# A change to a kernel

A Trainium2 kernel in Tile for eight cores. Each change is traced through the code before it is run; then its result is given, and at the end why.

## The inputs

From the reference program:

~~~python
D_MODEL = 2048
BATCH = 1
SEQ = 256
DEPTH = 2
N_A_LAYERS = DEPTH // 2
N_B_LAYERS = DEPTH - N_A_LAYERS
GDN_HEADS = 16
GDN_DK = 128
GDN_DV = 128
GDN_QK_WIDTH = GDN_HEADS * GDN_DK
GDN_V_WIDTH = GDN_HEADS * GDN_DV
GDN_CONV_CH = 2 * GDN_QK_WIDTH + GDN_V_WIDTH
GDN_PROJ = GDN_CONV_CH + GDN_V_WIDTH + 2 * GDN_HEADS
CONV_WIDTH = 4
CHUNK = 64
GDN_EPS = 1e-6
DIFF_HEADS = 16
DIFF_DK = D_MODEL // DIFF_HEADS // 2
DIFF_DV = 2 * DIFF_DK
DIFF_Q_WIDTH = 2 * DIFF_HEADS * DIFF_DK
DIFF_V_WIDTH = DIFF_HEADS * DIFF_DV
Q_BLOCK = 128
SUBLN_EPS = 1e-5
D_FF = 4 * D_MODEL
ALPHA = (2 * DEPTH) ** 0.25
BETA = (8 * DEPTH) ** -0.25
LN_EPS = 1e-5
kernel_name = "yoco_gdn_diffattn_hybrid"
_drawn_inputs = setup_float32
def setup_float32(seed: int = 0) -> dict:
    key = jax.random.key(0)
    ks = jax.random.split(key, 16)
    nrm = lambda k, shape, scale: jax.random.normal(k, shape, jnp.float32) * scale
    x = nrm(ks[0], (BATCH, SEQ, D_MODEL), 1.0)
    gdn_w_in = nrm(ks[1], (N_A_LAYERS, D_MODEL, GDN_PROJ), D_MODEL ** -0.5)
    gdn_conv_w = nrm(ks[2], (N_A_LAYERS, CONV_WIDTH, GDN_CONV_CH), CONV_WIDTH ** -0.5)
    gdn_a_log = jnp.log(jax.random.uniform(ks[3], (N_A_LAYERS, GDN_HEADS), jnp.float32, 1.0, 16.0))
    dt = jnp.exp(jax.random.uniform(ks[4], (N_A_LAYERS, GDN_HEADS), jnp.float32, math.log(1e-3), math.log(1e-1)))
    gdn_dt_bias = dt + jnp.log(-jnp.expm1(-dt))
    gdn_norm_w = 1.0 + nrm(ks[5], (N_A_LAYERS, GDN_DV), 0.02)
    gdn_w_out = nrm(ks[6], (N_A_LAYERS, GDN_V_WIDTH, D_MODEL), GDN_V_WIDTH ** -0.5 * BETA)
    diff_w_q = nrm(ks[7], (N_B_LAYERS, D_MODEL, DIFF_Q_WIDTH), D_MODEL ** -0.5)
    diff_lambda = nrm(ks[8], (N_B_LAYERS, 4, DIFF_DK), 0.1)
    diff_subln_w = 1.0 + nrm(ks[9], (N_B_LAYERS, DIFF_DV), 0.02)
    diff_w_o = nrm(ks[10], (N_B_LAYERS, DIFF_V_WIDTH, D_MODEL), DIFF_V_WIDTH ** -0.5 * BETA)
    shared_w_kv = nrm(ks[11], (D_MODEL, DIFF_Q_WIDTH + DIFF_V_WIDTH), D_MODEL ** -0.5)
    mlp_w_up = nrm(ks[12], (DEPTH, D_MODEL, D_FF), D_MODEL ** -0.5)
    mlp_w_down = nrm(ks[13], (DEPTH, D_FF, D_MODEL), D_FF ** -0.5 * BETA)
    ln_g = 1.0 + nrm(ks[14], (DEPTH, 2, D_MODEL), 0.02)
    ln_b = nrm(ks[15], (DEPTH, 2, D_MODEL), 0.02)
    return {"x": x, "gdn_w_in": gdn_w_in, "gdn_conv_w": gdn_conv_w, "gdn_a_log": gdn_a_log,
            "gdn_dt_bias": gdn_dt_bias, "gdn_norm_w": gdn_norm_w, "gdn_w_out": gdn_w_out,
            "diff_w_q": diff_w_q, "diff_lambda": diff_lambda, "diff_subln_w": diff_subln_w,
            "diff_w_o": diff_w_o, "shared_w_kv": shared_w_kv, "mlp_w_up": mlp_w_up,
            "mlp_w_down": mlp_w_down, "ln_g": ln_g, "ln_b": ln_b}
def setup_float32(seed=0):
    import zlib
    import numpy as np
    out = dict(_drawn_inputs(seed))
    spreads = {}
    factors = {'gdn_norm_w': 8.0, 'diff_subln_w': 21.499}
    for name, (base, spread) in spreads.items():
        noise = np.random.default_rng([zlib.crc32(name.encode()), seed]).standard_normal(out[name].shape)
        drawn = base * np.exp(spread * noise) if base else spread * noise
        out[name] = __import__('jax').numpy.asarray(drawn.astype(out[name].dtype))
    for name, factor in factors.items():
        out[name] = (out[name] * factor).astype(out[name].dtype)
    return out
def setup_inputs():
    return {k: jnp.asarray(v).astype(jnp.bfloat16) for k, v in setup_float32(0).items()}
~~~

## The kernel

This version passes the check below. Parts that the changes do not touch are left out, as marked.

~~~python
import math
import ml_dtypes
import numpy as np
import concourse.bass as bass
from concourse import mybir
BF = mybir.dt.bfloat16
F32 = mybir.dt.float32
ACT = mybir.ActivationFunctionType
ALU = mybir.AluOpType
AX = mybir.AxisListType
P = 128
KT = 16
ALPHA = 4.0 ** 0.25
LN_EPS = 1e-5
GDN_EPS = 1e-6
SUBLN_EPS = 1e-5
LAMBDA_INIT = 0.8 - 0.6 * math.exp(-0.3)
ALL = ("core_a", "core_b", "hbm")
GROUPS = [list(range(8))]
def input_shard_spec():
    return {
        "gdn_w_out": (None, None, ALL),
        "diff_w_q": (None, None, ALL),
        "diff_w_o": (None, None, ALL),
        "mlp_w_up": (None, None, ALL),
        "mlp_w_down": (None, ALL, None),
        "ln_g": (None, None, ALL),
        "ln_b": (None, None, ALL),
        "gdn_a_log": (None, ALL),
        "gdn_dt_bias": (None, ALL),
    }
def _constants():
# ... lines 33 to 38 left out
    triu = (i[:, None] <= i[None, :]).astype(np.float32)
    ident = np.eye(P, dtype=np.float32)
    neg = np.where(i[None, :] <= i[:, None], 0.0, -1e30).astype(np.float32)
    bf = np.concatenate([lv.reshape(P, 7 * P), triu, ident, neg], axis=1).astype(ml_dtypes.bfloat16)
    f32 = np.concatenate([triu, ident], axis=1).astype(np.float32)
    return bf, f32
def kernel(tc, ins, outs):
# ... lines 46 to 49 left out
    cf_d = nc.inline_tensor(cf_np, name="cf_table")
    from contextlib import ExitStack
    ET = mybir.EngineType
    SYNC = mybir.DependencyInfo(mybir.DependencyClass.Sync, mybir.DependencyReason.DATA)
    with ExitStack() as st:
# ... lines 55 to 60 left out
        gp = gst.enter_context(tc.sbuf_pool(name="gdn", bufs=1))
        def mm_tile(dt=F32, cols=512):
            return pmm.tile([P, cols], dt, name="mm")
        def sm_tile(dt=F32, cols=512):
            return psm.tile([P, cols], dt, name="sm")
        hist = []
        def load(eng, o, i, keep=8):
            ins_ = eng.dma_start(out=o, in_=i)
            if keep and len(hist) >= keep:
                tc.add_manual_dep(ins_.ins, hist[-keep].ins.name, SYNC, reason="bounded prefetch")
            hist.append(ins_)
        ones_f = const.tile([P, P], F32, name="ones_f")
        nc.vector.memset(ones_f[:], 1.0)
        warm = const.tile([P, 1], F32, name="warm")
        nc.scalar.activation(warm[:], ones_f[:, 0:1], ACT.Softplus)
        cbf = const.tile([P, 10 * P], BF, name="cbf")
        identt = const.tile([P, P], BF, name="identt")
        nc.scalar.dma_start(out=identt[:], in_=cbf_d[:, 8 * P:9 * P])
        ident = identt[:]
        pidv = nc.scalar.partition_id()
        xinb = wpool.tile([P, 4096], BF, name="w")
        xin = [xinb[:, h * 2048:(h + 1) * 2048] for h in range(2)]
        for h in range(2):
            for q in range(2):
                load(nc.sync, xin[h][:, q * 1024:(q + 1) * 1024], ins["x"][0, h * P:(h + 1) * P, q * 1024:(q + 1) * 1024])
        pid_sp = nc.sync.partition_id()
        cwn = const.tile([4, 3, 256], BF, name="cwn")
        nc.sync.dma_start(
            out=cwn[:],
            in_=ins["gdn_conv_w"][0].rearrange("j (s c) -> j s c", s=3)[:, :, bass.ds(pid_sp * 256, 256)])
        w_in = ins["gdn_w_in"][0]
        pidd = nc.vector.partition_id()
        cf = const.tile([P, 2 * P], F32, name="cf")
        nc.gpsimd.dma_start(out=cf[:], in_=cf_d[:, :])
        alog = const.tile([P, 2], BF, name="alog")
        dtb = const.tile([P, 2], BF, name="dtb")
        nc.gpsimd.dma_start(out=alog[:], in_=ins["gdn_a_log"][0, :].partition_broadcast(P))
        nc.gpsimd.dma_start(out=dtb[:], in_=ins["gdn_dt_bias"][0, :].partition_broadcast(P))
        nw = const.tile([P, P], BF, name="nw")
        sw = const.tile([P, P], BF, name="sw")
        lp = const.tile([P, 4, 64], BF, name="lp")
        lnn = const.tile([8, 256], BF, name="lnn")
        def late_loads():
            nc.gpsimd.dma_start(out=nw[:], in_=ins["gdn_norm_w"][0, :].partition_broadcast(P))
            nc.gpsimd.dma_start(out=sw[:], in_=ins["diff_subln_w"][0, :].partition_broadcast(P))
            nc.gpsimd.dma_start(
                out=lp[:].rearrange("p a b -> p (a b)"),
                in_=ins["diff_lambda"][0].rearrange("a b -> (a b)").partition_broadcast(P))
            nc.gpsimd.dma_start(out=lnn[0:4, :], in_=ins["ln_g"].rearrange("l s c -> (l s) c"))
            nc.gpsimd.dma_start(out=lnn[4:8, :], in_=ins["ln_b"].rearrange("l s c -> (l s) c"))
        lvmask = cbf[:, 0:7 * P].rearrange("p (l c) -> p l c", l=7)
        triu_b = cbf[:, 7 * P:8 * P]
# ... lines 113 to 115 left out
        onesD = const.tile([P, 1], BF, name="onesD")
        nc.vector.memset(onesD[:], 1.0 / 2048.0)
        nhalf = const.tile([P, 4], F32, name="nhalf")
        nc.vector.memset(nhalf[:], -0.5)
        epst = const.tile([P, 2], F32, name="epst")
        nc.vector.memset(epst[:, 0:1], 0.0)
        nc.vector.memset(epst[:, 1:2], LN_EPS / 8.0)
        def load_cols(src, c0, dyn, chunks=4, kt=KT, keep=2, eng=nc.sync):
            t = wpool.tile([P, 4096], BF, name="w")
            v = t[:].rearrange("p (k c) -> p k c", k=kt)
            ncol = 4096 // kt
            s = src[:, bass.ds((pidv if eng is nc.scalar else pid_sp) * ncol + c0, ncol)] if dyn else src[:, c0:c0 + ncol]
            s = s.rearrange("(k p) c -> p k c", p=P)
            step = kt // chunks
            for i in range(chunks):
                load(eng, v[:, i * step:(i + 1) * step, :], s[:, i * step:(i + 1) * step, :], keep)
            return v
        w_k = load_cols(w_in, 2048, True, keep=8, eng=nc.scalar)
        wabn = const.tile([P, KT, 32], BF, name="wabn")
        nc.scalar.dma_start(out=wabn[:], in_=w_in[:, 8192:8224].rearrange("(k p) c -> p k c", p=P))
        w_q = load_cols(w_in, 0, True, keep=8)
        nc.sync.dma_start(out=cbf[:], in_=cbf_d[:, :])
        w_v, w_z = [load_cols(w_in, 2048 * s, True, keep=8) for s in (2, 3)]
        xown_in = const.tile([P, 2, 256], BF, name="xown_in")
        nc.sync.dma_start(
            out=xown_in[:], in_=ins["x"][0, :, bass.ds(pid_sp * 256, 256)].rearrange("(h p) c -> p h c", p=P))
        gb3 = const.tile([P, 2, 256], BF, name="gb3")
# ... lines 143 to 156 left out
        for h in range(2):
            for n in names:
                if n in alias:
                    rb[n, h] = rb[alias[n], h]
                    continue
                shp, dt = ([P, 8, 2], F32) if n[0] == "s" else ([P, 8, 260 if n[0] == "x" else 256], BF)
                rb[n, h] = recv.tile(shp, dt, name=f"r_{n}{h}")
        cc = st.enter_context(tc.collective(
            replica_groups=GROUPS, shared_outs=[rb[n, h][:] for h in range(2) for n in names if n not in alias],
            sems=len(rb)))
        sem = {key: cc.sems[i] for i, key in enumerate(rb)}
        st.enter_context(tc.manual_schedule(engines={ET.PE, ET.DVE, ET.Activation, ET.Pool}))
        def send(key, src):
            cc.remote_dma_broadcast_einops(rb[key][:], src, remote_sem=sem[key], repeat="R p f -> S p R f")
        def send_a2a(key, src):
            cc.remote_dma_broadcast_einops(rb[key][:], src, remote_sem=sem[key], rearrange="R p S f -> S p R f")
        def recvd(key):
            cc.wait_inc(sem[key], 16, acquire=[rb[key][:]])
            return rb[key]
        xT = gp.tile([P, KT, 256], BF, name="xT")
        n = 0
        for h in range(2):
            for g in range(4):
                ps = mm_tile(BF, 1024)
                for q in range(4):
                    k = 4 * g + q
                    nc.tensor.transpose(ps[:, q * P:(q + 1) * P], xin[h][:, k * P:(k + 1) * P], ident)
                nc.vector.tensor_copy(xT[:, 4 * g:4 * g + 4, h * P:(h + 1) * P], ps[:, 0:512].rearrange("p (q c) -> p q c", q=4))
                n += 1
        def flat(ap):
            return ap.rearrange("p u c -> p (u c)")
        pbuf = gp.tile([P, 6, 259], BF, name="pbuf")
        nc.vector.memset(pbuf[:, :, 0:3], 0.0)
        diag = gp.tile([P, 6, 4, P], BF, name="diag")
        cw = const.tile([P, 6, 4], F32, name="cw")
        def make_diag(s, eng=nc.vector):
            for t in range(2):
                for j in range(4):
                    eng.tensor_scalar(diag[:, 2 * s + t, j, :], ident, cw[:, 2 * s + t, j:j + 1], None, op0=ALU.mult)
        def proj(s, w):
            for t in range(2):
                ps = mm_tile()
                for k in range(KT):
                    nc.tensor.matmul(ps[:, 0:256], w[:, k, t * P:(t + 1) * P], xT[:, k, :],
                                     start=(k == 0), stop=(k == KT - 1))
                    if k % 4 == 3 and k < KT - 1:
                        yield
                cp = nc.vector.tensor_copy if t else nc.scalar.copy
                cp(pbuf[:, 2 * s + t, 3:259], ps[:, 0:256])
                yield
        sl = {}
        def conv(s, split=False):
            ps = mm_tile()
            for hd in range(2):
                for h in range(2):
                    u = 2 * h + hd
                    for j in range(4):
                        nc.tensor.matmul(ps[:, u * P:(u + 1) * P], pbuf[:, 2 * s + hd, h * P + j:h * P + j + P],
                                         diag[:, 2 * s + hd, j, :], start=(j == 0), stop=(j == 3))
                if hd == 0:
                    yield
            th = gp.tile([P, 512], F32, name="th")
            nc.scalar.activation(th[:], ps[:], ACT.Tanh, scale=0.5)
            if split:
                yield
            t = gp.tile([P, 4, P], BF, name=f"sl{s}")
            nc.vector.scalar_tensor_tensor(t[:].rearrange("p u c -> p (u c)"), th[:], 1.0, ps[:], op0=ALU.add, op1=ALU.mult)
            sl[s] = t
            yield
        pk = proj(1, w_k)
        for _ in range(4):
            next(pk)
        ps = sm_tile(BF, 1024)
        for s in range(3):
            for t in range(2):
                i = 2 * s + t
                nc.tensor.transpose(ps[:, 4 * i:4 * i + 4], cwn[:, s, t * P:(t + 1) * P], ident[0:4, 0:4])
        nc.vector.tensor_copy(cw[:].rearrange("p a b -> p (a b)"), ps[:, 0:24])
        make_diag(2, nc.gpsimd)
        make_diag(1)
        for _ in pk:
            pass
        gps = sm_tile()
        for h in range(2):
            for k in range(KT):
                nc.tensor.matmul(gps[:, 32 * h:32 * h + 32], xT[:, k, h * P:(h + 1) * P], wabn[:, k, :],
                                 start=(k == 0), stop=(k == KT - 1))
        gs = gp.tile([P, 64], F32, name="gs")
        nc.vector.tensor_copy(gs[:], gps[:, 0:64])
        g4 = [P, 2, 2]
        gv = gs[:].rearrange("p (h c) -> p h c", h=2)
        av = gp.tile(g4, F32, name="av")
        nc.vector.tensor_tensor(av[:], gv[:, :, bass.ds(pidd * 2 + 16, 2)],
                                dtb[:].unsqueeze(1).to_broadcast(g4), op=ALU.add)
        bv = gp.tile(g4, F32, name="bv")
        nc.vector.tensor_copy(bv[:], gv[:, :, bass.ds(pidd * 2, 2)])
        spl = gp.tile(g4, F32, name="spl")
        nc.scalar.activation(spl[:], av[:], ACT.Softplus)
        ea = const.tile([P, 2], F32, name="ea")
        nc.scalar.activation(ea[:], alog[:], ACT.Exp)
        g = gp.tile([P, 4], F32, name="g")
        nc.vector.scalar_tensor_tensor(g[:].rearrange("p (h c) -> p h c", h=2), spl[:], -1.0,
                                       ea[:].unsqueeze(1).to_broadcast(g4), op0=ALU.mult, op1=ALU.mult)
        grow = gp.tile([P, 4, P], F32, name="grow")
        nc.vector.tensor_copy(grow[:], g[:].unsqueeze(2).to_broadcast([P, 4, P]))
        def sumsq(s, scale, eps, nm):
            ss = gp.tile([P, 4], F32, name="ss" + nm)
            junk = gp.tile([P, 4, P], BF, name="junk")
            for u in range(4):
                if u % 2:
                    nc.vector.scalar_tensor_tensor(junk[:, u, :], sl[s][:, u, :], scale, sl[s][:, u, :],
                                                   op0=ALU.mult, op1=ALU.mult, accum_out=ss[:, u:u + 1])
                else:
                    nc.scalar.activation(junk[:, u, :], sl[s][:, u, :], ACT.Square, scale=scale ** 0.5, accum_out=ss[:, u:u + 1])
            r = gp.tile([P, 4], F32, name="r" + nm)
            nc.gpsimd.tensor_scalar(r[:], ss[:], eps, None, op0=ALU.add)
            nc.gpsimd.tensor_tensor(r[:], r[:], nhalf[:, 0:4], op=ALU.pow)
            return r
        def run(gen):
            for _ in gen:
                pass
        kT = gp.tile([P, 4, 2, P], BF, name="kT")
        qn = gp.tile([P, 6, P], BF, name="qn")
        qT = gp.tile([P, 6, P], BF, name="qT")
        vb = gp.tile([P, 4, P], BF, name="vb")
        kx = gp.tile([P, 4, P], BF, name="kx")
        AT = gp.tile([P, 4, P], BF, name="AT")
        rqe = gp.tile([P, 2], F32, name="rqe")
        nwh = const.tile([P, P], BF, name="nwh")
        zw = {}
        def z_gen(h):
            zps = mm_tile()
            for k in range(KT):
                nc.tensor.matmul(zps[:, 0:256], xT[:, k, h * P:(h + 1) * P], w_z[:, k, :],
                                 start=(k == 0), stop=(k == KT - 1))
                if k % 4 == 3 and k < KT - 1:
                    yield
            zt = gp.tile([P, 256], F32, name=f"zt{h}")
            nc.scalar.activation(zt[:], zps[:, 0:256], ACT.Tanh, scale=0.5)
            yield
            nc.vector.scalar_tensor_tensor(zt[:], zt[:], 1.0, zps[:, 0:256], op0=ALU.add, op1=ALU.mult)
            zw[h] = gp.tile([P, 2, P], BF, name=f"zw{h}")
            nc.vector.tensor_tensor(zw[h][:], zt[:].rearrange("p (h c) -> p h c", h=2),
                                    nwh[:].unsqueeze(1).to_broadcast([P, 2, P]), op=ALU.mult)
        def filler():
            yield from proj(0, w_q)
            yield from proj(2, w_v)
            yield from conv(0)
            rq = sumsq(0, float(P), P * 4 * GDN_EPS, "q")
            cv = conv(2)
            next(cv)
            yield
            nc.vector.tensor_tensor(rqe[:], rq[:, 2:4], eg[:, 2:4], op=ALU.mult)
            for u in range(4):
                nc.vector.tensor_scalar(qn[:, u, :], sl[0][:, u, :], rq[:, u:u + 1], None, op0=ALU.mult)
            for d in range(2):
                nc.vector.tensor_scalar(qn[:, 4 + d, :], sl[0][:, 2 + d, :], rqe[:, d:d + 1], None, op0=ALU.mult)
            nc.gpsimd.tensor_scalar(nwh[:], nw[:], 0.5, None, op0=ALU.mult)
            yield from cv
            tp = sm_tile(BF, 1024)
            for i in range(6):
                nc.tensor.transpose(tp[:, i * P:(i + 1) * P], qn[:, i, :], ident)
            nc.vector.tensor_copy(flat(qT[:]), tp[:, 0:768])
            yield
            for u in range(4):
                nc.vector.tensor_scalar(vb[:, u, :], sl[2][:, u, :], hb[:, u:u + 1], None, op0=ALU.mult)
            zg = z_gen(0)
            next(zg)
            yield
            at_ = sm_tile()
            for u in range(4):
                nc.tensor.matmul(at_[:, u * P:(u + 1) * P], kT[:, u, 0, :], qT[:, u, :], start=True, stop=True)
            nc.vector.tensor_tensor(flat(AT[:]), at_[:], flat(mdec[:]), op=ALU.mult)
            yield
            yield from zg
            yield from z_gen(1)
        fl = filler()
        def fill(n):
            for _ in range(n):
                next(fl, None)
        ck = conv(1, True)
        next(ck)
        next(ck)
        gq = sm_tile()
        nc.tensor.matmul(gq[:, 0:4], triu_f, g[:], start=True, stop=True)
        nc.tensor.matmul(gq[:, 4:8], ones_f[:], g[:], start=True, stop=True)
        gr = sm_tile()
        for u in range(4):
            nc.tensor.matmul(gr[:, u * P:(u + 1) * P], grow[:, u, :], triu_f, start=True, stop=True)
        G = gp.tile([P, 8], F32, name="G")
        nc.vector.tensor_copy(G[:], gq[:, 0:8])
        next(ck)
        fill(2)
        rk = sumsq(1, 1.0, 4 * GDN_EPS, "k")
        late_loads()
        gl = gp.tile([P, 4], F32, name="gl")
        nc.vector.tensor_tensor(gl[:], G[:, 4:8], G[:, 0:4], op=ALU.subtract)
        dec = gp.tile([P, 4, P], F32, name="dec")
# ... lines 355 to 357 left out
        edec = gp.tile([P, 4, P], BF, name="edec")
        tb = gp.tile(g4, F32, name="tb")
        nc.scalar.activation(tb[:], bv[:], ACT.Tanh, scale=0.5)
        eg = gp.tile([P, 8], F32, name="eg")
        nc.scalar.activation(eg[:, 0:4], G[:, 0:4], ACT.Exp)
        nc.scalar.activation(eg[:, 4:8], gl[:], ACT.Exp)
        nc.scalar.activation(edec[:], dec[:], ACT.Exp)
        beta = gp.tile([P, 4], F32, name="beta")
        nc.vector.tensor_scalar(beta[:], tb[:].rearrange("p h c -> p (h c)"), 1.0, 0.5, op0=ALU.add, op1=ALU.mult)
        hb = gp.tile([P, 4], F32, name="hb")
        nc.vector.tensor_scalar(hb[:], beta[:], 0.5, None, op0=ALU.mult)
        mdec = gp.tile([P, 4, P], BF, name="mdec")
        mdec0 = gp.tile([P, 4, P], BF, name="mdec0")
        fill(4)
        rkb = gp.tile([P, 4], F32, name="rkb")
        nc.vector.tensor_tensor(rkb[:], rk[:], beta[:], op=ALU.mult)
        rkx = gp.tile([P, 4], F32, name="rkx")
        kn = gp.tile([P, 4, 2, P], BF, name="kn")
        kTf = kT[:].rearrange("p u i c -> p (u i c)")
        tpa, tpb = sm_tile(BF, 1024), sm_tile(BF, 1024)
        ua = sm_tile()
        U = gp.tile([P, 4, P], BF, name="U")
        Ul = gp.tile([P, 7, 4, P], BF, name="Ul")
        E0 = gp.tile([P, 4, P], BF, name="E0")
        D0 = gp.tile([P, 4, P], BF, name="D0")
        for u in range(4):
            nc.vector.tensor_scalar(kn[:, u, 0, :], sl[1][:, u, :], rk[:, u:u + 1], None, op0=ALU.mult)
            if u < 2:
                nc.scalar.activation(kn[:, u, 1, :], sl[1][:, u, :], ACT.Copy, scale=rkb[:, u:u + 1])
            else:
                nc.vector.tensor_scalar(kn[:, u, 1, :], sl[1][:, u, :], rkb[:, u:u + 1], None, op0=ALU.mult)
        nc.vector.tensor_tensor(mdec[:], edec[:], triu_b.unsqueeze(1).to_broadcast([P, 4, P]), op=ALU.mult)
        nc.vector.tensor_tensor(mdec0[:], mdec[:], lvmask[:, 0, :].unsqueeze(1).to_broadcast([P, 4, P]), op=ALU.mult)
        fill(1)
        for u in range(4):
            for i in range(2):
                tp = tpa if u < 2 else tpb
                nc.tensor.transpose(tp[:, (2 * (u % 2) + i) * P:(2 * (u % 2) + i + 1) * P], kn[:, u, i, :], ident)
        nc.scalar.copy(kTf[:, 0:512], tpa[:, 0:512])
        nc.vector.tensor_copy(kTf[:, 512:1024], tpb[:, 0:512])
        make_diag(0)
        fill(1)
        for u in range(4):
            nc.tensor.matmul(ua[:, u * P:(u + 1) * P], kT[:, u, 0, :], kT[:, u, 1, :], start=True, stop=True)
        uac = gp.tile([P, 4, P], BF, name="uac")
        nc.scalar.copy(flat(uac[:]), ua[:])
        nc.vector.tensor_tensor(flat(Ul[:, 0]), flat(uac[:]), flat(mdec0[:]), op=ALU.mult)
        nc.vector.tensor_tensor(flat(U[:]), flat(uac[:]), flat(mdec[:]), op=ALU.mult)
        nc.vector.tensor_tensor(Ul[:, 1], U[:], lvmask[:, 1, :].unsqueeze(1).to_broadcast([P, 4, P]), op=ALU.mult)
        fill(2)
        dps = sm_tile(BF, 1024)
        for u in range(4):
            nc.tensor.transpose(dps[:, u * P:(u + 1) * P], Ul[:, 0, u, :], ident)
        for h in range(2):
            nc.vector.tensor_tensor(D0[:, 2 * h:2 * h + 2, :], ident.unsqueeze(1).to_broadcast([P, 2, P]),
                                    dps[:, 256 * h:256 * h + 256].rearrange("p (u c) -> p u c", u=2), op=ALU.subtract)
        nc.vector.tensor_tensor(E0[:], ident.unsqueeze(1).to_broadcast([P, 4, P]), Ul[:, 0], op=ALU.subtract)
        for n in range(2, 7):
            eng = nc.vector if n < 3 else nc.gpsimd
            eng.tensor_tensor(Ul[:, n], U[:], lvmask[:, n, :].unsqueeze(1).to_broadcast([P, 4, P]), op=ALU.mult)
        nc.vector.tensor_tensor(rkx[:, 0:2], rk[:, 0:2], eg[:, 4:6], op=ALU.mult)
        nc.vector.tensor_tensor(rkx[:, 2:4], rkb[:, 2:4], eg[:, 2:4], op=ALU.mult)
        for u in range(4):
            nc.gpsimd.tensor_scalar(kx[:, u, :], sl[1][:, u, :], rkx[:, u:u + 1], None, op0=ALU.mult)
        E = {h: E0[:, 2 * h:2 * h + 2, :] for h in range(2)}
        D = {h: D0[:, 2 * h:2 * h + 2, :] for h in range(2)}
        def inv_level(n):
            Pm, de, ee = {}, {}, {}
            for h in range(2):
                pp = sm_tile()
                for d in range(2):
                    nc.tensor.matmul(pp[:, d * P:(d + 1) * P], Ul[:, n, 2 * h + d, :], D[h][:, d, :], start=True, stop=True)
                Pm[h] = gp.tile([P, 2, P], BF, name=f"Pm{h}")
                nc.scalar.activation(flat(Pm[h][:]), pp[:, 0:256], ACT.Copy, scale=-1.0)
            fill(1)
            for h in range(2):
                if n < 6:
                    de = sm_tile()
                    for d in range(2):
                        nc.tensor.matmul(de[:, d * P:(d + 1) * P], E[h][:, d, :], Pm[h][:, d, :], start=True, stop=True)
                    D2 = gp.tile([P, 2, P], BF, name=f"D{h}_{n % 2}")
                    nc.vector.tensor_tensor(flat(D2[:]), flat(D[h]), de[:, 0:256], op=ALU.add)
                    D[h] = D2[:]
            for h in range(2):
                ee = sm_tile()
                for d in range(2):
                    dst = ee[:, d * P:(d + 1) * P]
                    nc.tensor.matmul(dst, ident, E[h][:, d, :], start=True, stop=False)
                    nc.tensor.matmul(dst, Pm[h][:, d, :], E[h][:, d, :], start=False, stop=True)
                E2 = gp.tile([P, 2, P], BF, name=f"E{h}_{n % 2}")
                (nc.vector.tensor_copy if n == 6 and h == 0 else nc.scalar.copy)(flat(E2[:]), ee[:, 0:256])
                E[h] = E2[:]
        fill(1)
        for n in range(1, 7):
            inv_level(n)
            fill(1)
        def rms_og(pool, o_ps, zwt, eps):
            return rms_gate(pool, o_ps, rms_r(pool, o_ps, eps), zwt)
        def rms_r(pool, o_ps, eps):
            junk = pool.tile([P, P], BF, name="rjunk")
            ss = pool.tile([P, 2], F32, name="rss")
            for hd in range(2):
                nc.scalar.activation(junk[:], o_ps[:, hd * P:(hd + 1) * P], ACT.Square,
                                     scale=P ** -0.5, accum_out=ss[:, hd:hd + 1])
            r = pool.tile([P, 2], F32, name="rrr")
            nc.vector.tensor_scalar(r[:], ss[:], eps, None, op0=ALU.add)
            nc.gpsimd.tensor_tensor(r[:], r[:], nhalf[:, 0:2], op=ALU.pow)
            return r
        def rms_gate(pool, o_ps, r, zwt):
            og = pool.tile([P, 2, P], BF, name="rog")
            for hd in range(2):
                nc.vector.scalar_tensor_tensor(og[:, hd, :], o_ps[:, hd * P:(hd + 1) * P], r[:, hd:hd + 1],
                                               zwt[:, hd, :], op0=ALU.mult, op1=ALU.mult)
            return og
        def rms_T(og, payload):
            pt = sm_tile(BF, 1024)
            for hd in range(2):
                nc.tensor.transpose(pt[:, hd * P:(hd + 1) * P], og[:, hd, :], ident)
            nc.vector.tensor_copy(payload, pt[:, 0:256])
        vnA, vnB = sm_tile(), mm_tile()
# ... lines 478 to 480 left out
        for d in range(2):
            nc.tensor.matmul(wp[:, d * P:(d + 1) * P], kx[:, 2 + d, :], E[1][:, d, :], start=True, stop=True)
        vnew = gp.tile([P, 4, P], BF, name="vnew")
        nc.vector.tensor_copy(flat(vnew[:, 0:2, :]), vnA[:, 0:256])
        nwT = gp.tile([P, 2, P], BF, name="nwT")
        nc.scalar.activation(flat(nwT[:]), wp[:, 0:256], ACT.Copy, scale=-1.0)
        fill(1)
        sps = sm_tile()
        for d in range(2):
            nc.tensor.matmul(sps[:, d * P:(d + 1) * P], kx[:, d, :], vnew[:, d, :], start=True, stop=True)
        oA = sm_tile()
        for d in range(2):
            nc.tensor.matmul(oA[:, d * P:(d + 1) * P], AT[:, d, :], vnew[:, d, :], start=True, stop=True)
        S = gp.tile([P, 2, P], BF, name="S")
        nc.scalar.copy(flat(S[:]), sps[:, 0:256])
        rA = rms_r(gp, oA, GDN_EPS)
        fill(1)
        for d in range(2):
            nc.tensor.matmul(vnB[:, d * P:(d + 1) * P], E[1][:, d, :], vb[:, 2 + d, :], start=True, stop=False)
            nc.tensor.matmul(vnB[:, d * P:(d + 1) * P], nwT[:, d, :], S[:, d, :], start=False, stop=True)
        nc.vector.tensor_copy(flat(vnew[:, 2:4, :]), vnB[:, 0:256])
        fill(1)
        oB = mm_tile()
        for d in range(2):
            dst = oB[:, d * P:(d + 1) * P]
            nc.tensor.matmul(dst, AT[:, 2 + d, :], vnew[:, 2 + d, :], start=True, stop=False)
            nc.tensor.matmul(dst, qT[:, 4 + d, :], S[:, d, :], start=False, stop=True)
        while 0 not in zw:
            fill(1)
        ogA = rms_gate(gp, oA, rA, zw[0])
        rB = rms_r(gp, oB, GDN_EPS)
        fill(2)
        payA = gp.tile([P, 256], BF, name="payA")
        rms_T(ogA, payA[:])
        send(("o", 0), payA[:])
        fill(20)
        payB = gp.tile([P, 256], BF, name="payB")
        rms_T(rms_gate(gp, oB, rB, zw[1]), payB[:])
        send(("o", 1), payB[:])
        lpm = const.tile([P, 2, 64], F32, name="lpm")
        nc.gpsimd.tensor_tensor(lpm[:], lp[:, 0::2, :], lp[:, 1::2, :], op=ALU.mult)
        swl = const.tile([P, P], BF, name="swl")
        nc.gpsimd.tensor_scalar(swl[:], sw[:], 1.0 - LAMBDA_INIT, None, op0=ALU.mult)
        xo = const.tile([P, 2, 256], BF, name="xo")
        ps = sm_tile(BF, 1024)
        for h in range(2):
            for t in range(2):
                nc.tensor.transpose(ps[:, (2 * h + t) * P:(2 * h + t + 1) * P], xown_in[:, h, t * P:(t + 1) * P], ident)
        nc.vector.tensor_copy(xo[:].rearrange("p h c -> p (h c)"), ps[:, 0:512])
        ps = sm_tile(BF, 1024)
        for t in range(2):
            nc.tensor.transpose(ps[:, 8 * t:8 * t + 8], lnn[:, t * P:(t + 1) * P], ident[0:8, 0:8])
        lnp = const.tile([P, 2, 8], F32, name="lnp")
        nc.vector.tensor_copy(lnp[:].rearrange("p a b -> p (a b)"), ps[:, 0:16])
        agn = const.tile([P, 2, 4], F32, name="agn")
        nc.vector.tensor_scalar(agn[:], lnp[:, :, 0:4], ALPHA, None, op0=ALU.mult)
        pays = {}
        for i in range(3):
            for h in range(2):
                pays[i, h] = const.tile([P, 2, 130], BF, name=f"ypay{i}{h}")
                nc.gpsimd.tensor_copy(pays[i, h][:, :, 128:129], lnp[:, :, i:i + 1])
                nc.gpsimd.tensor_copy(pays[i, h][:, :, 129:130], lnp[:, :, 4 + i:5 + i])
        xog = const.tile([P, 2, 256], BF, name="xog")
        for t in range(2):
            nc.vector.tensor_scalar(xog[:, :, t * P:(t + 1) * P], xo[:, :, t * P:(t + 1) * P], agn[:, t, 0:1], None,
                                    op0=ALU.mult)
        lps = const.tile([P, 2], F32, name="lps")
        nc.vector.tensor_reduce(lps[:], lpm[:], axis=AX.X, op=ALU.add)
        lpe = const.tile([P, 2], F32, name="lpe")
        nc.scalar.activation(lpe[:], lps[:], ACT.Exp)
        neglam = const.tile([P, 1], F32, name="neglam")
# ... lines 552 to 556 left out
        def ch_tile(h):
            return pch[h].tile([P, 512], F32, name=f"ch{h}")
        def ln_send(h, idx, psrc, res, resg, xkey):
            if resg is not None:
                pay = pays[idx, h]
                for t in range(2):
                    nc.vector.scalar_tensor_tensor(pay[:, t, 0:128], psrc[:, t * P:(t + 1) * P], lnp[:, t, idx:idx + 1],
                                                   resg[:, t * P:(t + 1) * P], op0=ALU.mult, op1=ALU.add)
                send((xkey, h), pay[:].rearrange("p t c -> p (t c)"))
            y = sb.tile([P, 256], BF, name="y")
            nc.vector.scalar_tensor_tensor(y[:], res, ALPHA, psrc, op0=ALU.mult, op1=ALU.add)
            y2 = sb.tile([P, 256], BF, name="y2")
            nc.scalar.activation(y2[:], y[:], ACT.Square)
            return y, y2
        def ln_part(h, idx, yy):
            sp = sm_tile()
            for c, src in enumerate(yy):
                for t in range(2):
                    nc.tensor.matmul(sp[:, c:c + 1], src[:, t * P:(t + 1) * P], onesD[:], start=(t == 0), stop=(t == 1))
            stt = sb.tile([P, 2], F32, name="stt")
            nc.vector.tensor_tensor(stt[:], sp[:, 0:2], epst[:], op=ALU.add)
            send((f"s{idx + 1}", h), stt[:])
        def ln_stats(h, idx):
            sall = recvd((f"s{idx + 1}", h))
            mv = sb.tile([P, 2], F32, name="mv")
            nc.vector.tensor_reduce(mv[:], sall[:].rearrange("p r s -> p s r"), axis=AX.X, op=ALU.add)
            nm = sb.tile([P, 1], F32, name="nm")
            nc.vector.tensor_scalar(nm[:], mv[:, 0:1], -1.0, None, op0=ALU.mult)
            var = sb.tile([P, 1], F32, name="var")
            nc.vector.scalar_tensor_tensor(var[:], mv[:, 0:1], nm[:], mv[:, 1:2], op0=ALU.mult, op1=ALU.add)
            r1 = sb.tile([P, 2], F32, name="r1")
            nc.gpsimd.tensor_tensor(r1[:, 0:1], var[:], nhalf[:, 0:1], op=ALU.pow)
            return r1, nm
        def ln_bcast(rn):
            r1, nm = rn
            nc.vector.tensor_tensor(r1[:, 1:2], r1[:, 0:1], nm[:], op=ALU.mult)
            bp = sm_tile()
            for c in range(2):
                nc.tensor.matmul(bp[:, c * P:(c + 1) * P], r1[:, c:c + 1].to_broadcast([P, P]), ident_f, start=True, stop=True)
            bs = sb.tile([P, 2, P], F32, name="bs")
            nc.scalar.copy(bs[:].rearrange("p a c -> p (a c)"), bp[:, 0:256])
            return bs
        def ln_own(h, idx, bs, keep):
            q2 = sb.tile([P, 2, P], F32, name="q2")
            t1 = sb.tile([P, 2, P], F32, name="t1")
            for t in range(2):
                nc.scalar.activation(q2[:, t, :], bs[:, 1, :], ACT.Identity, scale=lnp[:, t, idx:idx + 1],
                                     bias=lnp[:, t, 4 + idx:5 + idx])
            nc.vector.tensor_tensor(t1[:], pays[idx, h][:, :, 0:128], bs[:, 0:1, :].to_broadcast([P, 2, P]), op=ALU.mult)
            xo_ = sb.tile([P, 256], BF, name=f"x{idx}own")
            nc.vector.tensor_tensor(xo_[:].rearrange("p (t c) -> p t c", t=2), t1[:], q2[:], op=ALU.add)
            xg_ = sb.tile([P, 256], BF, name=f"x{idx}ownG")
# ... lines 609 to 613 left out
        def last_part(h):
            ps = fold(h, "a2")
            y = sb.tile([P, 256], F32, name="yl")
            stt = sb.tile([P, 2], F32, name="stl")
            nc.vector.scalar_tensor_tensor(y[:], ps[:, 0:256], 1.0, xtok[h][:], op0=ALU.mult, op1=ALU.add,
                                           accum_out=stt[:, 0:1])
            y2 = sb.tile([P, 256], BF, name="y2")
            nc.scalar.activation(y2[:], y[:], ACT.Square, scale=2048.0 ** -0.5, accum_out=stt[:, 1:2])
            send(("s4", h), stt[:])
            return y
        def last_ln(h, y):
            sall = recvd(("s4", h))
            mv = sb.tile([P, 2], F32, name="mv")
            nc.vector.tensor_reduce(mv[:], sall[:].rearrange("p r s -> p s r"), axis=AX.X, op=ALU.add)
            nm = sb.tile([P, 2], F32, name="nml")
            nc.vector.tensor_scalar(nm[:, 0:1], mv[:, 0:1], -1.0 / 2048.0 ** 2, None, op0=ALU.mult)
            nc.vector.tensor_scalar(mv[:, 1:2], mv[:, 1:2], LN_EPS, None, op0=ALU.add)
            var = sb.tile([P, 1], F32, name="var")
            nc.vector.scalar_tensor_tensor(var[:], mv[:, 0:1], nm[:, 0:1], mv[:, 1:2], op0=ALU.mult, op1=ALU.add)
            nc.vector.tensor_scalar(nm[:, 1:2], mv[:, 0:1], -1.0 / 2048.0, None, op0=ALU.mult)
            r1 = sb.tile([P, 2], F32, name="r1")
            nc.gpsimd.tensor_tensor(r1[:, 0:1], var[:], nhalf[:, 0:1], op=ALU.pow)
            t0 = sb.tile([P, 256], F32, name="tl0")
            nc.vector.scalar_tensor_tensor(t0[:], y[:], nm[:, 1:2], gb3[:, 0, :], op0=ALU.add, op1=ALU.mult)
            fp = sb.tile([P, 256], BF, name="fpay")
# ... lines 639 to 643 left out
        def folded(h, xkey):
            xa = recvd((xkey, h))
            nrhs = 130 if h == 0 else 128
            def rhs(k):
                return xa[:, k // 2, (k % 2) * 130:(k % 2) * 130 + nrhs]
            return rhs, nrhs
        def fold_cols(h, key, ps, n):
            v = ps[:, 0:n * 130].rearrange("p (n c) -> p n c", n=n) if h == 0 else \
                ps[:, 0:n * 128].rearrange("p (n c) -> p n c", n=n)
            if h == 0:
                t = const.tile([P, n, 2], F32, name=f"cf_{key}")
                nc.scalar.copy(t[:], v[:, :, 128:130])
                coefs[key] = t
            return v[:, :, 0:128], coefs[key]
        def rest(cft, n, bs, tag):
            q = sb.tile([P, n, P], BF, name="q_" + tag)
            for i in range(n):
                nc.scalar.activation(q[:, i, :], bs[:, 1, :], ACT.Identity, scale=cft[:, i, 0:1], bias=cft[:, i, 1:2])
            return q
        def denorm(v, cft, n, bs, tag, q=None):
            if q is None:
                q = rest(cft, n, bs, tag)
            m1 = sb.tile([P, n, P], F32, name="m_" + tag)
            nc.vector.tensor_tensor(m1[:], v, bs[:, 0:1, :].to_broadcast([P, n, P]), op=ALU.mult)
            return m1, q
        def out_proj(h, w, okey):
            o = recvd((okey, h))
            ps = ch_tile(h)
            for t in range(2):
                for k in range(KT):
                    nc.tensor.matmul(ps[:, t * P:(t + 1) * P], w[:, k, t * P:(t + 1) * P],
                                     o[:, k // 2, (k % 2) * P:(k % 2 + 1) * P], start=(k == 0), stop=(k == KT - 1))
                if t == 0:
                    if okey == "o2":
                        ln_own(h, 1, lnb[h], xr[1])
                    yield "O0"
            return ps
        def mlp(h, l, idx, xkey, akey, keep):
            rhs, nr = folded(h, xkey)
            hT = sb.tile([P, 8, P], BF, name="hT")
            bs = None
            for lo, hi in ((0, 3), (3, 6), (6, 8)):
# ... lines 686 to 706 left out
                nc.vector.scalar_tensor_tensor(hT[:, lo:hi, :], m1[:], 0.0, m1[:], op0=ALU.max, op1=ALU.mult)
                yield "B" if lo == 0 else f"U{hi - 1}"
            pay = sb.tile([P, 8, 256], BF, name="apay")
            for c in range(4):
# ... lines 711 to 718 left out
                else:
# ... lines 720 to 723 left out
                    if c == 2:
                        tp = sm_tile(BF, 1024)
                        for t in range(2):
                            nc.tensor.transpose(tp[:, t * P:(t + 1) * P], keep[h][0][:, t * P:(t + 1) * P], ident)
                        xt = sb.tile([P, 256], F32, name="xt")
                        nc.scalar.activation(xt[:], tp[:, 0:256], ACT.Copy, scale=ALPHA)
                        xtok[h] = xt
                (nc.vector.tensor_copy if c % 2 else nc.scalar.copy)(
                    pay[:, 2 * c:2 * c + 2, :].rearrange("p a b -> p (a b)"), ps[:])
                if c == 0:
# ... lines 734 to 737 left out
        def fold(h, akey):
            a = recvd((akey, h))
            ps = sm_tile()
            for r in range(8):
                nc.tensor.matmul(ps[:, 0:256], ident, a[:, r, :], start=(r == 0), stop=(r == 7))
            return ps
        kTs = const.tile([P, 2, 256], BF, name="kTs")
        vs = const.tile([P, 2, 256], BF, name="vs")
        qz = {}
        for h in range(2):
            qz[h] = const.tile([P, 2, 2, P], BF, name=f"qz{h}")
            nc.gpsimd.memset(qz[h][:], 0.0)
        def attn_proj(h, w, tag):
            rhs, nr = frhs[h]
            ps = ch_tile(h)
            for t in range(2):
                for k in range(KT):
                    nc.tensor.matmul(ps[:, t * nr:(t + 1) * nr], w[:, k, t * P:(t + 1) * P], rhs(k),
                                     start=(k == 0), stop=(k == KT - 1))
                if t == 0:
                    yield tag + "0"
            return ps
        frhs = {}
        lnb = {}
        def attn(h, keep):
            frhs[h] = folded(h, "x2")
            psk = yield from attn_proj(h, wkv_k, "K")
            yield "K1"
            rn = ln_stats(h, 1)
            yield "N"
            psq = yield from attn_proj(h, wq, "Q")
            yield "Q1"
            bs = ln_bcast(rn)
# ... lines 771 to 777 left out
            yield "B"
            psv = yield from attn_proj(h, wkv_v, "V")
            v, cft = fold_cols(h, "v", psv, 2)
            m1, q = denorm(v, cft, 2, bs, "u2")
            vT = sb.tile([P, 2, P], BF, name="vT")
# ... lines 783 to 785 left out
            pm = sb.tile([P, 2, 2, 256], BF, name="pm")
            mx = sb.tile([P, 4], F32, name="mx")
            sm = sb.tile([P, 4], F32, name="sms")
            nb = sb.tile([P, 4], F32, name="nb")
            ri = sb.tile([P, 2, 2], F32, name="ri")
            at = sb.tile([P, 2, 256], BF, name="at")
            t1 = sb.tile([P, 2, 256], BF, name="at1")
            sps = []
            for hd in range(2):
                ps = sm_tile()
                sps.append(ps)
                for c in range(2):
                    d = ps[:, c * 256:c * 256 + nk]
                    nc.tensor.matmul(d, qz[h][:, hd, c, :], kTs[:, hd, 0:nk], start=True, stop=False)
                    nc.tensor.matmul(ps[:, c * 256 + nk - P:c * 256 + nk], ident, negm, start=False, stop=True)
            for hd in range(2):
                ps = sps[hd]
# ... lines 803 to 805 left out
                for c in range(2):
                    i = 2 * hd + c
                    nc.scalar.activation(pm[:, hd, c, 0:nk], ps[:, c * 256:c * 256 + nk], ACT.Exp, scale=0.125,
                                         bias=nb[:, i:i + 1], accum_out=sm[:, i:i + 1])
            for hd in range(2):
# ... lines 811 to 817 left out
            for t in range(2):
                nc.tensor.transpose(vtp[:, t * P:(t + 1) * P], vT[:, t, :], ident)
            nc.scalar.copy(vs[:, h, :], vtp[:, 0:256])
            tp = sm_tile(BF, 1024)
            for hd in range(2):
                for b in range(h + 1):
                    nc.tensor.transpose(tp[:, (2 * hd + b) * P:(2 * hd + b + 1) * P], at[:, hd, b * P:(b + 1) * P], ident)
            aT = sb.tile([P, 2, 2, P], BF, name="aT")
            tv = tp[:, 0:512].rearrange("p (h b c) -> p h b c", h=2, b=2)
            nc.vector.tensor_copy(aT[:, :, 0:h + 1, :], tv[:, :, 0:h + 1, :])
            yield "T"
            o_ps = sm_tile()
            for hd in range(2):
                for b in range(h + 1):
                    nc.tensor.matmul(o_ps[:, hd * P:(hd + 1) * P], aT[:, hd, b, :], vs[:, b, hd * P:(hd + 1) * P],
                                     start=(b == 0), stop=(b == h))
            ro = rms_r(sb, o_ps, SUBLN_EPS)
            yield "P"
            og = rms_gate(sb, o_ps, ro, swl[:].unsqueeze(1).to_broadcast([P, 2, P]))
            pay = sb.tile([P, 256], BF, name="pay")
            rms_T(og, pay[:])
# ... lines 839 to 842 left out
        def chain(h):
            def norm(idx, ps, res, resg, xkey, tag):
                yy = ln_send(h, idx, ps[:, 0:256], res, resg, xkey)
                yield tag
                ln_part(h, idx, yy)
                yield "M"
            ps = yield from out_proj(h, w_out, "o")
            yield from norm(0, ps, xo[:, h, :], xog[:, h, :], "x1", "O1")
            yield from mlp(h, 0, 0, "x1", "a1", xr[0])
            ps = fold(h, "a1")
            yield from norm(1, ps, xr[0][h][0][:], xr[0][h][1][:], "x2", "F")
            yield from attn(h, xr[1])
            ps = yield from out_proj(h, wo, "o2")
            yield from norm(2, ps, xr[1][h][0][:], xr[1][h][1][:], "x3", "O1")
            yield from mlp(h, 1, 2, "x3", "a2", xr[2])
            y = last_part(h)
            yield "F"
            last_ln(h, y)
            yield "L"
        ch = [chain(0), chain(1)]
        order = (
            "aababaaabaabbabbabaaabbbabbaaaaaaabbbbabbbabaaaaaabaaabbbaab"
            "bbabaabbabaaaabaaabaaaabaaabbaaababbbbbbbbbbababbbbbbbbb")
        for c in order:
            next(ch["ab".index(c)], None)
        for c in ch:
            for _ in c:
                pass
~~~

## The check

Each version is built for the chip and then run in the instruction-level simulator with its race detector on. The run must end, and the outputs must be finite and agree with the reference within bounds. A version can fail by a data race, a semaphore race, a deadlock, NaN or inf, wrong values, a read of memory that it has not written, or a refusal by the build. The simulator fills memory that was never written with NaN and refuses most reads of bytes that still belong to an earlier tile. Tile gives a tile its slot at its first write; tiles of one tag take their slots in the order in which the code first writes them, while other ready work may be reordered; a deadlock over slots is found when the kernel is built. The race detector takes semaphore waits and drains, with what follows from them, as order. Queue order serves between TensorE's matmuls and transposes, except in the row-tile case below; on another engine it does not order a compute instruction's write after an earlier compute instruction's read, whatever the distance. It also counts as data races, when nothing orders them, two engines on one PSUM bank and 32-partition quadrant, reads included; two matmuls from different row tiles of one tiling mode into one bank and quadrant; and two Pool instructions in which different Q7 cores both read or both write the same 16 partitions, the cores being counted from each operand's start partition. A wait on an engine's compute instruction covers its earlier compute instructions. Most reads of SBUF or PSUM bytes last written under another tensor's name are refused, padding included.

## Change 1, to the kernel above

~~~diff
--- before.py
+++ after.py
@@ -89,7 +89,6 @@
             out=cwn[:],
             in_=ins["gdn_conv_w"][0].rearrange("j (s c) -> j s c", s=3)[:, :, bass.ds(pid_sp * 256, 256)])
         w_in = ins["gdn_w_in"][0]
-        pidd = nc.vector.partition_id()
         cf = const.tile([P, 2 * P], F32, name="cf")
         nc.gpsimd.dma_start(out=cf[:], in_=cf_d[:, :])
         alog = const.tile([P, 2], BF, name="alog")
@@ -173,6 +172,7 @@
         def recvd(key):
             cc.wait_inc(sem[key], 16, acquire=[rb[key][:]])
             return rb[key]
+        pidd = nc.vector.partition_id()
         xT = gp.tile([P, KT, 256], BF, name="xT")
         n = 0
         for h in range(2):
@@ -234,6 +234,9 @@
         nc.vector.tensor_copy(cw[:].rearrange("p a b -> p (a b)"), ps[:, 0:24])
         make_diag(2, nc.gpsimd)
         make_diag(1)
+        for t in range(2):
+            for j in range(4):
+                nc.scalar.activation(diag[:, t, j, :], ident, ACT.Copy, scale=cw[:, t, j:j + 1])
         for _ in pk:
             pass
         gps = sm_tile()
@@ -300,19 +303,20 @@
                                     nwh[:].unsqueeze(1).to_broadcast([P, 2, P]), op=ALU.mult)
         def filler():
             yield from proj(0, w_q)
-            yield from proj(2, w_v)
+            pv = proj(2, w_v)
+            for _ in range(4):
+                next(pv)
+                yield
             yield from conv(0)
             rq = sumsq(0, float(P), P * 4 * GDN_EPS, "q")
-            cv = conv(2)
-            next(cv)
-            yield
+            yield from pv
             nc.vector.tensor_tensor(rqe[:], rq[:, 2:4], eg[:, 2:4], op=ALU.mult)
             for u in range(4):
                 nc.vector.tensor_scalar(qn[:, u, :], sl[0][:, u, :], rq[:, u:u + 1], None, op0=ALU.mult)
             for d in range(2):
                 nc.vector.tensor_scalar(qn[:, 4 + d, :], sl[0][:, 2 + d, :], rqe[:, d:d + 1], None, op0=ALU.mult)
             nc.gpsimd.tensor_scalar(nwh[:], nw[:], 0.5, None, op0=ALU.mult)
-            yield from cv
+            yield from conv(2)
             tp = sm_tile(BF, 1024)
             for i in range(6):
                 nc.tensor.transpose(tp[:, i * P:(i + 1) * P], qn[:, i, :], ident)
@@ -337,6 +341,7 @@
         ck = conv(1, True)
         next(ck)
         next(ck)
+        fill(3)
         gq = sm_tile()
         nc.tensor.matmul(gq[:, 0:4], triu_f, g[:], start=True, stop=True)
         nc.tensor.matmul(gq[:, 4:8], ones_f[:], g[:], start=True, stop=True)
@@ -382,10 +387,7 @@
         D0 = gp.tile([P, 4, P], BF, name="D0")
         for u in range(4):
             nc.vector.tensor_scalar(kn[:, u, 0, :], sl[1][:, u, :], rk[:, u:u + 1], None, op0=ALU.mult)
-            if u < 2:
-                nc.scalar.activation(kn[:, u, 1, :], sl[1][:, u, :], ACT.Copy, scale=rkb[:, u:u + 1])
-            else:
-                nc.vector.tensor_scalar(kn[:, u, 1, :], sl[1][:, u, :], rkb[:, u:u + 1], None, op0=ALU.mult)
+            nc.vector.tensor_scalar(kn[:, u, 1, :], sl[1][:, u, :], rkb[:, u:u + 1], None, op0=ALU.mult)
         nc.vector.tensor_tensor(mdec[:], edec[:], triu_b.unsqueeze(1).to_broadcast([P, 4, P]), op=ALU.mult)
         nc.vector.tensor_tensor(mdec0[:], mdec[:], lvmask[:, 0, :].unsqueeze(1).to_broadcast([P, 4, P]), op=ALU.mult)
         fill(1)
@@ -395,7 +397,6 @@
                 nc.tensor.transpose(tp[:, (2 * (u % 2) + i) * P:(2 * (u % 2) + i + 1) * P], kn[:, u, i, :], ident)
         nc.scalar.copy(kTf[:, 0:512], tpa[:, 0:512])
         nc.vector.tensor_copy(kTf[:, 512:1024], tpb[:, 0:512])
-        make_diag(0)
         fill(1)
         for u in range(4):
             nc.tensor.matmul(ua[:, u * P:(u + 1) * P], kT[:, u, 0, :], kT[:, u, 1, :], start=True, stop=True)
@@ -417,8 +418,6 @@
             eng.tensor_tensor(Ul[:, n], U[:], lvmask[:, n, :].unsqueeze(1).to_broadcast([P, 4, P]), op=ALU.mult)
         nc.vector.tensor_tensor(rkx[:, 0:2], rk[:, 0:2], eg[:, 4:6], op=ALU.mult)
         nc.vector.tensor_tensor(rkx[:, 2:4], rkb[:, 2:4], eg[:, 2:4], op=ALU.mult)
-        for u in range(4):
-            nc.gpsimd.tensor_scalar(kx[:, u, :], sl[1][:, u, :], rkx[:, u:u + 1], None, op0=ALU.mult)
         E = {h: E0[:, 2 * h:2 * h + 2, :] for h in range(2)}
         D = {h: D0[:, 2 * h:2 * h + 2, :] for h in range(2)}
         def inv_level(n):
@@ -450,16 +449,19 @@
         fill(1)
         for n in range(1, 7):
             inv_level(n)
+            if n == 3:
+                for u in range(4):
+                    nc.gpsimd.tensor_scalar(kx[:, u, :], sl[1][:, u, :], rkx[:, u:u + 1], None, op0=ALU.mult)
             fill(1)
         def rms_og(pool, o_ps, zwt, eps):
             return rms_gate(pool, o_ps, rms_r(pool, o_ps, eps), zwt)
-        def rms_r(pool, o_ps, eps):
+        def rms_r(pool, o_ps, eps, tag=""):
             junk = pool.tile([P, P], BF, name="rjunk")
-            ss = pool.tile([P, 2], F32, name="rss")
+            ss = pool.tile([P, 2], F32, name="rss" + tag)
             for hd in range(2):
                 nc.scalar.activation(junk[:], o_ps[:, hd * P:(hd + 1) * P], ACT.Square,
                                      scale=P ** -0.5, accum_out=ss[:, hd:hd + 1])
-            r = pool.tile([P, 2], F32, name="rrr")
+            r = pool.tile([P, 2], F32, name="rrr" + tag)
             nc.vector.tensor_scalar(r[:], ss[:], eps, None, op0=ALU.add)
             nc.gpsimd.tensor_tensor(r[:], r[:], nhalf[:, 0:2], op=ALU.pow)
             return r
@@ -507,8 +509,8 @@
             nc.tensor.matmul(dst, qT[:, 4 + d, :], S[:, d, :], start=False, stop=True)
         while 0 not in zw:
             fill(1)
+        rB = rms_r(gp, oB, GDN_EPS, "b")
         ogA = rms_gate(gp, oA, rA, zw[0])
-        rB = rms_r(gp, oB, GDN_EPS)
         fill(2)
         payA = gp.tile([P, 256], BF, name="payA")
         rms_T(ogA, payA[:])
~~~

### Trace

1. Hunks in the diff's order.
 - `pidd = nc.vector.partition_id()` moves from before the constant loads to after `recvd`, inside `manual_schedule`. It is a DVE register value.
 - Eight ACT copies write `diag[:, t, j, :]`, t 0..1 and j 0..3, from `ident` with scale `cw`.
 - `filler`: `proj(2, w_v)` is split in two around `conv(0)` and `sumsq(0)`, and `conv(2)` runs whole. Tags `mm`, `th`, `sl0`, `sl2`, `junk`.
 - `fill(3)` is added between the second and third `next(ck)`. Tag `mm`.
 - `kn[:, u, 1, :]` for u 0 and 1 moves from ACT to DVE.
 - `make_diag(0)` is removed.
 - The four Pool writes of `kx` move to after `inv_level(3)`.
 - `rms_r` gets a `tag`; `rB` uses `rssb` and `rrrb` and now precedes `ogA`.

2. `pidd`. Is it read before its new assignment? Printed readers are `gv[:, :, bass.ds(pidd * 2 + 16, 2)]` and `bass.ds(pidd * 2, 2)`, both DVE operations well after `recvd`. `load_cols` reads `pidv` and `pid_sp`, not `pidd`. Lines 143 to 156 are left out, but a DVE register would serve only a DVE instruction there. The Trainium skill does not say how a partition id is fetched. In code order the fetch precedes both uses on the same engine.

3. `diag` for s=0. Removed writer: `make_diag(0)`, rows 2*0+t for t 0..1. New writer: `diag[:, t, j, :]`, rows 0 and 1, all four j, scale `cw[:, t, j:j + 1]`, the same coefficients. `cw` is filled by `nc.vector.tensor_copy(cw[:]..., ps[:, 0:24])` just above, covering 6*4 columns. A `[P, 1]` fp32 scale on an ACT Copy was already used here with `rkb`; the ScalarE page allows per-partition pointer scales. Other writers touch rows 2..3 (DVE) and 4..5 (Pool), so bytes are disjoint. `conv(0)` reads rows 0 and 1 later; Tile supplies the cross-engine wait.

4. Pull count of `filler`. `proj` yields at k=3, 7, 11 and after its copy: 4 per t, 8 in all. `conv` without split yields twice. New order:
 - `fill(3)`: pulls 1 to 3 (proj 0). `fill(2)`: 4, 5. `fill(4)`: 6, 7, 8, then pull 9 is the first of `pv`.
 - `fill(1)`: 10. `fill(1)`: 11. `fill(2)`: 12 (pv t=0 copied) and 13 (conv(0), hd 0).
 - `fill(1)` before the levels: 14, conv(0) done, `sl[0]` set.
 - Level 1: 15 (`sumsq(0)`, pv 5), 16. Level 2: 17, 18 (pv's last copy). Level 3: 19 (`rqe`, `qn`, `nwh`, conv(2) hd 0), 20.
 - Level 4: 21 (`qT`), 22 (`vb`, zg 1). Level 5: 23 (`AT`), 24. Level 6: 25, 26 (tanh of z 0).
 - After the levels: 27 (`zw[0]`, z 1 starts), 28, 29, then `fill(2)`: 30, 31 (`zw[1]`).

5. Does any pull meet a name that does not yet exist? `eg` is read at pull 19; it is written before `fill(4)`. `hb` and `mdec` are made before the levels, with `mdec` written before pull 10; they are read at pulls 22 and 23. `kT` is filled before pull 11. `nw` comes from `late_loads()`, called before pull 6. `conv(0)` at pull 13 needs `pbuf` rows 0 and 1, done at pull 8. `conv(2)` at 19 needs rows 4 and 5, done at 18. `pbuf[:, :, 0:3]` is zeroed once at the start. All names hold.

6. Are results ready for the tail? `vb` (22) precedes `vnA`. `AT` (23) precedes `oA`. `qT` (21) precedes `oB`. `zw[0]` is set at 27, so the `while` loop does nothing. `zw[1]` is set at 31, before `payB`. The later `fill(20)` draws only the default of `next(fl, None)`.

7. Tag `mm` around `fill(3)`. The tile of `conv(1)` stays live until the third `next(ck)`, while `proj(0)` takes a second slot. With one slot PE would wait for `scalar_tensor_tensor`, which follows the `G` copy on DVE, which needs `gq` queued behind the projection on PE: a cycle. The pool lines are left out, so is there a second slot? In the earlier code the pulls were 2, 4, 1, 1, 2, 1 and 12, making 23; then `zg` ran at 24 and 25, and `vnB` was written on PE between 25 and 26. `zps` of z 0 was then still to be read by its tanh at pull 26, which begins with matmuls on PE. With one slot `vnB` would wait on `zps`, whose last matmuls follow on PE. That code built, so `mm` has at least two slots. The new overlap needs two.

8. Other `mm` overlaps. Pulls 12 and 13: the pv t=0 tile ends in a copy at 12, then `conv(0)` takes one and releases it at 14; pv t=1 starts at 15. So no pv tile is open across `conv(0)`. At the tail, zps1 opens at 27, after zps0's last DVE read in the same pull. `vnB` is written after 28 with zps1 open: two live. Its DVE copy into `vnew` precedes pull 29 and `oB`, so `oB` can take that slot while zps1 remains open. Can `oB` be forced onto zps1's slot? Slots come from a free pool, and the freed one is `vnB`'s. At most two are live at any point.

9. Tag `sm`. `tp` at pull 21 and `at_` at 23 now fall inside levels 4 and 5, after both `pp` tiles. Both `pp` are emptied by ACT copies issued before `fill(1)`, and `de` is not yet written. `tp` and `at_` are emptied by DVE within their own pull. `oA` stays open over pull 28, which takes no `sm` tile. `gr` may be open across `fill(3)` and `fill(2)`, which take only `mm`. No new nesting arises.

10. One-slot SBUF tags. `th`: conv(1) writes it before `fill(3)` and reads it at the third `next(ck)`; only projection work, the `gq` and `gr` matmuls and the `G` copy fall between. conv(0) ends at 14, conv(2) begins at 19. `junk`: `sumsq(1)` is complete in program order before pull 15. `rjunk` is written by ACT for `rA`, then for `rB`, and never read.

11. `rB` before `ogA`. With a shared `rrr` the second write would wait for `ogA`'s read of `rA`, which is now later. The change gives `rB` names `rssb` and `rrrb`, both written before being read: `accum_out` fills two columns, then `nc.vector.tensor_scalar(r[:], ss[:], ...)`. `rog` is still first written for A and reused for B after A's transposes. `sb` callers keep the default. Growth is two 8-byte rows plus padding.

12. `kx`. Pool reads `sl[1]` and `rkx`, both final before the levels; `sl1` has no later writer. Readers, `wp` and `sps`, come after level 6. Pool operations all start at partition 0, so each core keeps its own 16 partitions. `kn` on DVE: `rkb` is an SBUF fp32 `[P, 1]` scalar at the same start partition; the transposes read it after.

13. PSUM banks. `rB` reads `oB` on ACT while `ogA` reads `oA` on DVE. The PSUM page makes any two engines on one bank and quadrant a collision; two live tiles never share a bank, since PSUM tiles are padded to one. The ACT read of `oA` is ordered before `ogA` through `rA`: ACT, DVE, Pool, then DVE.

14. Weights. `w_q`, `w_v`, `w_z` still finish on PE in that order (8, 18, 31), so slots for later loads free in the same order.

15. Weighing. No printed line yields a fault. The riskiest new access is `fill(3)` opening an `mm` tile while `conv(1)` holds one; it closes because `vnB` already overlapped an unfinished `zps`. What remains open is the moved `partition_id` and the free-pool choice for `oB`. The forecast is a pass.

Verdict before the run: it passes the check (chance of passing: 86 in 100).

### Result

The version passed the check.

## Why change 1 passed

A near version deadlocked:

~~~text
concourse.bass_interp.DeadlockException: Deadlock detected!
Tile rrr_1021 (needed by I-1022, InstTensorScalarPtr from kernel.py::463) is waiting for a slot of tag 'rrr' (without tag= or offset=, a tile's tag is its name) of pool 'gdn' (bufs=1); all of that tag's slots are held by rrr_996.
Tile w_230 (needed by I-231, InstDMACopy from kernel.py::68) is waiting for a slot of tag 'w' (without tag= or offset=, a tile's tag is its name) of pool 'w' (bufs=11); all of that tag's slots are held by w_175, w_180, w_185, w_190, w_195, w_200, w_205, w_210, w_215, w_220, w_225.
If the tiles on a line above must be live at the same time, raise bufs= for their tag or give some of them another tag.
[cut]
~~~

From that version to this one:

~~~diff
--- before.py
+++ after.py
@@ -235,4 +235,7 @@
         make_diag(2, nc.gpsimd)
         make_diag(1)
+        for t in range(2):
+            for j in range(4):
+                nc.scalar.activation(diag[:, t, j, :], ident, ACT.Copy, scale=cw[:, t, j:j + 1])
         for _ in pk:
             pass
@@ -411,5 +414,4 @@
                                     dps[:, 256 * h:256 * h + 256].rearrange("p (u c) -> p u c", u=2), op=ALU.subtract)
         nc.vector.tensor_tensor(E0[:], ident.unsqueeze(1).to_broadcast([P, 4, P]), Ul[:, 0], op=ALU.subtract)
-        make_diag(0)
         for n in range(2, 7):
             eng = nc.vector if n < 3 else nc.gpsimd
@@ -454,11 +456,11 @@
         def rms_og(pool, o_ps, zwt, eps):
             return rms_gate(pool, o_ps, rms_r(pool, o_ps, eps), zwt)
-        def rms_r(pool, o_ps, eps):
+        def rms_r(pool, o_ps, eps, tag=""):
             junk = pool.tile([P, P], BF, name="rjunk")
-            ss = pool.tile([P, 2], F32, name="rss")
+            ss = pool.tile([P, 2], F32, name="rss" + tag)
             for hd in range(2):
                 nc.scalar.activation(junk[:], o_ps[:, hd * P:(hd + 1) * P], ACT.Square,
                                      scale=P ** -0.5, accum_out=ss[:, hd:hd + 1])
-            r = pool.tile([P, 2], F32, name="rrr")
+            r = pool.tile([P, 2], F32, name="rrr" + tag)
             nc.vector.tensor_scalar(r[:], ss[:], eps, None, op0=ALU.add)
             nc.gpsimd.tensor_tensor(r[:], r[:], nhalf[:, 0:2], op=ALU.pow)
@@ -508,5 +510,5 @@
         while 0 not in zw:
             fill(1)
-        rB = rms_r(gp, oB, GDN_EPS)
+        rB = rms_r(gp, oB, GDN_EPS, "b")
         ogA = rms_gate(gp, oA, rA, zw[0])
         fill(2)
@@ -862,6 +864,6 @@
         ch = [chain(0), chain(1)]
         order = (
-            "aababaaaaabaaaabbabbbbabbbaaaaabaabbbbabbbabaaaaaabaaabbbaab"
-            "bbabaabbabaaaababaabaaababaabaabbbbbbbbbbaabbbbabbbbabab")
+            "aababaaabaabbabbabaaabbbabbaaaaaaabbbbabbbabaaaaaabaaabbbaab"
+            "bbabaabbabaaaabaaabaaaabaaabbaaababbbbbbbbbbababbbbbbbbb")
         for c in order:
             next(ch["ab".index(c)], None)
~~~

The swap of `rB` and `ogA` could break most easily. `nc.vector.tensor_scalar(r[:], ss[:], eps, ...)` inside the second `rms_r` writes `rrr` on DVE. With one slot, that write needs the slot held by `rA`, which is freed only after `ogA = rms_gate(gp, oA, rA, zw[0])` reads it. After the swap that read is a later DVE instruction, and `manual_schedule` lists DVE, so the queue would block itself.

The near version has the swapped order with both `rms_r` calls under plain names, and its message says it: `rrr_1021` waits for tag `rrr` of pool `gdn` (bufs=1), held by `rrr_996`. The `w_230` line is likely a knock-on, since later weight loads need slots freed by work behind the stall.

Here `"rrr" + tag` with `"b"` gives `rB` its own slot. Plain `rss` would not have cycled: its earlier reader, `rA`'s `tensor_scalar`, comes first. The deciding rule is tag slots held until the last read, with manual order, from the message and code. In the kernel before the change, `ogA` stood ahead of `rB`, which protected the single `rrr` slot.

The other new overlap, `fill(3)`, needs two `mm` slots, which the old kernel already needed for `vnB` beside `zps`.

On a chip. No chip run of this version is shown, and a pass in the simulator leaves that open.

The trace in hindsight. The forecast was right. Step 11 decided it: it saw that a shared `rrr` would make the second write wait for `ogA`'s now later read, and that `"b"` removes this. Step 9 is false where it says "`gr` may be open across `fill(3)` and `fill(2)`": `fill(3)` runs before `gq = sm_tile()` and `gr`, so `gr` can be open across `fill(2)` alone. The 31 pulls recount as stated, but step 14 is false where it has `w_z` finish on PE at pull 31: its last matmuls are in pull 30, ahead of the tanh, and pull 31 only makes `zw[1]` on DVE; the order of the three weights still holds. Step 7's slot count was inferred, the pool lines being left out. The pass settles, for the build and the simulator, the moved `partition_id` and the slot for `oB` that step 15 left open.

To carry over. When a manually ordered change moves the second writer of a one-slot tag ahead of the first tile's last reader on the same engine, check whether the second tile has its own tag; without one the writer blocks its own queue.
